# A change to a kernel

A Trainium2 kernel in raw Bass. Each change is traced through the code before it is run; then its result is given, and at the end why.

## The inputs

From the reference program:

~~~python
D_MODEL = 1024
BATCH = 1
SEQ = 512
DEPTH = 1
GRID_W = 64
PLE_DIM = 256
ATT_HEADS = 8
ATT_KV_HEADS = 2
HEAD_DIM = 128
Q_BLOCK = 128
ROPE_THETA = 10000.0
DN_HEADS = 8
DN_DK = 128
DN_DV = 128
CONV_K = 5
CHUNK = 64
EPS = 1e-6
ATT_W = ATT_HEADS * HEAD_DIM
KV_W = ATT_KV_HEADS * HEAD_DIM
DN_KW = DN_HEADS * DN_DK
DN_VW = DN_HEADS * DN_DV
IN_SIZES = (ATT_W, KV_W, KV_W, ATT_W,
            DN_KW, DN_KW, DN_VW, 2 * DN_HEADS, 2 * DN_HEADS, DN_VW,
            D_MODEL, D_MODEL)
IN_W = ATT_W + 2 * KV_W + ATT_W + 2 * DN_KW + DN_VW + 4 * DN_HEADS + DN_VW + 2 * D_MODEL
DEPTH_2 = 2
N_MIXERS = 2
SB_HEADS = 16
SB_HEAD_DIM = D_MODEL // SB_HEADS
DIFF_HEADS = 8
DIFF_HEAD_DIM = D_MODEL // (2 * DIFF_HEADS)
DIFF_V_DIM = 2 * DIFF_HEAD_DIM
ROPE_THETA_2 = 500000.0
ROT_DIM = DIFF_HEAD_DIM // 4
D_FF = -(-8 * D_MODEL // (3 * 256)) * 256
NEG_INF = -1e30
N_SB = (DEPTH_2 + 1) // 2
N_DIFF = DEPTH_2 // 2
_drawn_inputs = setup_inputs
def setup_inputs(seed=0):
    out = dict(first_inputs(seed))
    for name, value in second_inputs(seed + 1).items():
        if name != "x":
            out[name + "_2"] = value
    return out
def setup_inputs(seed=0):
    import zlib
    import numpy as np
    out = dict(_drawn_inputs(seed))
    spreads = {}
    factors = {'q_norm': 8.0,
     'k_norm': 8.0,
     'dn_norm': 3.491,
     'norm_post': 3.733,
     'ple_norm': 4.334,
     'attn_norm_2': 4.256,
     'q_norm_2': 8.0,
     'k_norm_2': 8.0,
     'lambda_q1_2': 4.366,
     'lambda_k1_2': 3.401,
     'lambda_q2_2': 3.251,
     'lambda_k2_2': 8.0,
     'sub_norm_2': 146.119,
     'ffn_norm_2': 4.393}
    for name, (base, spread) in spreads.items():
        noise = np.random.default_rng([zlib.crc32(name.encode()), seed]).standard_normal(out[name].shape)
        drawn = base * np.exp(spread * noise) if base else spread * noise
        out[name] = __import__('jax').numpy.asarray(drawn.astype(out[name].dtype))
    for name, factor in factors.items():
        out[name] = (out[name] * factor).astype(out[name].dtype)
    return out
~~~

## The kernel

This version passes the check below. Parts that the changes do not touch are left out, as marked.

~~~python
import math
from contextlib import ExitStack
import numpy as np
import concourse.bass as bass
from concourse import mybir
F32 = mybir.dt.float32
F32R = mybir.dt.float32r
I32 = mybir.dt.int32
ALU = mybir.AluOpType
ACT = mybir.ActivationFunctionType
AX_X = mybir.AxisListType.X
S = 512
# ... lines 13 to 25 left out
CONST_NAMES = ["ones", "ident", "blk64", "rot_b", "tri_u", "tri_l", "neg_tri_l", "neg_ones",
# ... lines 27 to 36 left out
PE_B, DV_B, AC_B, PO_B = 0.86, 0.69, 0.62, 1.25
# ... lines 38 to 49 left out
        self.kind, self.key, self.n = kind, key, n
# ... lines 51 to 53 left out
class Slots:
    def __init__(self, n):
        self.held, self.before, self.i = [False] * n, [None] * n, -1
    def ready(self):
        return not all(self.held)
    def take(self):
        n = len(self.held)
        i = next(j % n for j in range(self.i + 1, self.i + 1 + n) if not self.held[j % n])
        self.i, self.held[i] = i, True
        return i, self.before[i]
    def give(self, i, by):
        self.held[i], self.before[i] = False, by
# ... lines 66 to 69 left out
    def ready(self, n=1):
        return sum(not h and self.order.due(t) for h, t in zip(self.held, self.free_at)) >= n
    def take(self):
        i = min((i for i, h in enumerate(self.held) if not h), key=lambda i: self.free_at[i])
        self.held[i] = True
        b = self.ids[i]
        self.order.uses[b] += 1
        self.order.fills[b] += self.told
        u = Use(b, self.order.uses[b], self.order.fills[b])
        u.slot, u.t, u.home = i, self.free_at[i], self
        return u
    def give(self, u):
        self.held[u.slot] = False
        self.free_at[u.slot] = self.order.bank_free[u.b] = self.order.now
class Operand:
    def __init__(self, sem, hi, lo):
        self.sem, self.hi, self.lo = sem, hi, lo
        self.ready, self.seen, self.t = {}, set(), {}
class Order:
    def __init__(self):
        self.steps, self.at, self.count = [], {}, {}
        self.clock = {"PE": 0.0, "DV": 0.0, "AC": 0.0, "PO": 0.0, "DMA": 0.0}
# ... lines 92 to 94 left out
        self.now, self.margin, self.block = 0.0, MARGIN, 0
        self.pair_done, self.n_pair_marks, self.pair_t = {}, 0, {}
    def behind(self, *steps):
        self.now = max([self.now] + [s.t for s in steps if s])
    def due(self, t):
        return self.forced or t <= self.clock["PE"] - self.margin
    def add(self, kind, *key, cost=(), after=0.0, u=None):
        n = self.count[kind] = self.count.get(kind, 0) + 1
        st = Step(kind, key, n)
        self.steps.append(st)
        self.at[(kind,) + key] = st
        t = max(self.now, after)
        if u:
            st.u, t = u, max(t, u.t)
        if cost and cost[0][0] == "PE" and self.aside != (kind not in ("mul", "tok")):
            self.aside = not self.aside
            self.clock["PE"] += CHANGE
        for q, c in cost:
            t = self.clock[q] = max(self.clock[q], t + (HOP if cost[0][0] != "PE" or t > self.now else 0.0)) + c
            if q == "PE" and kind[:3] == "lv_":
                t += TAIL_32
        self.now = st.t = t
        return st
    def main(self, kind, *key, cost=(), after=0.0, u=None):
        self.now = self.clock["PE"]
        return self.add(kind, *key, cost=cost, after=after, u=u)
    def spawn(self, lane, gen):
        self.lanes.setdefault(lane, [[], 0.0, False, ""])[0].append(gen)
    def advance(self, lane):
        n = len(self.steps)
        self.now = max(lane[1], 0.0)
# ... lines 126 to 131 left out
        lane[1] = self.now
        return not lane[2]
    def step(self, force=False):
        moved = False
        names = sorted(self.lanes, key=lambda n: PRIORITY.get(n[:4], 3))
# ... lines 137 to 146 left out
    def runs(self, lane):
        return lane[0] and lane[1] <= self.clock["PE"] - self.margin and self.dry(lane, SLACK)
    def dry(self, lane, slack):
        return all(self.clock[q] <= self.clock["PE"] + slack for q in lane[3].split())
    def begins(self, lane):
        return max([lane[1]] + [self.clock[q] for q in lane[3].split() if q != "PE"])
    def drain(self, *names):
        n = 0
        while any(self.lanes[k][0] for k in (names or list(self.lanes)) if k in self.lanes):
# ... lines 156 to 172 left out
def arrange(o, n_pairs):
    main = Banks(o, [0, 1])
    def split(p, parts=range(4), half=None):
        if p >= n_pairs:
            return
        for a in parts:
            if half != 1:
                st = o.main("w_hi", p, a, cost=[("AC", AC_B)])
                st.after = o.pair_done.get(p - 2)
            if half != 0:
                o.pair_t[p] = o.main("w_lo", p, a, cost=[("DV", DV_B)], after=o.at["w_hi", p, a].t).t
                if a == 3 and p + 2 < n_pairs:
                    o.main("load", p + 2)
    def block(u, op, k, first, last, fine=True):
# ... lines 187 to 196 left out
        t = max(op.t.get(k, 0.0), u.t if first else 0.0, o.pair_t[p] if b == 0 else 0.0)
# ... lines 198 to 209 left out
    def gemm(op, K, done):
# ... lines 211 to 217 left out
        done(u)
        o.step()
    def gemm2(op, dones, banks=main):
        o.until(lambda: banks.ready(2))
        us = [banks.take() for _ in dones]
        o.clock["PE"] = max([o.clock["PE"]] + [u.t for u in us])
# ... lines 224 to 227 left out
        for u, done in zip(us, dones):
            done(u)
        o.step()
    def gemm_tok(op, done):
# ... lines 232 to 234 left out
        for tb in range(4):
# ... lines 236 to 239 left out
            o.clock["PE"] = max(o.clock["PE"], u.t, o.pair_t[p])
# ... lines 241 to 247 left out
            done(tb, u)
# ... lines 249 to 251 left out
    def low(op, k, kind, *key, then=None):
        t_hi = o.now
        def run():
            st = o.main(kind, *key, cost=[("DV", DV_B)], after=t_hi)
# ... lines 256 to 265 left out
        st = o.add(kind, *key, cost=cost, u=u)
# ... lines 267 to 270 left out
    raw_h, k_uses = Operand("u_lo", "u_h", "u_l"), []
    for a in range(4):
        o.clock["AC"] = max(o.clock["AC"], 6.0 + 2.1 * a)
        split(0, [a])
        for k in (2 * a, 2 * a + 1):
            st = o.main("u_x", k, cost=[("AC", AC_B), ("DV", DV_B)])
            raw_h.ready[k], raw_h.t[k] = ("u_lo", st.n), st.t
# ... lines 278 to 299 stand in the diff
        banked("ar_ss", key, cost=[("PE", PE_B), ("AC", AC_B), ("AC", AC_B)])
        o.behind(turned)
        yield "DV"
        o.add("ar_rot", key, cost=[("DV", DV_B), ("PO", PO_B)])
        yield "DV"
        iq, q_old = None, None
        if key[0] == "q":
            while not q_slots.ready():
                yield "DV"
            iq, q_old = q_slots.take()
# ... lines 310 to 322 stand in the diff
    us = [kbanks.take(), kbanks.take()]
    for k in range(KT):
        for u in us:
            block(u, raw_h, k, k == 0, k == KT - 1)
        if 2 <= k <= 5:
            o.main("norm_sq", k + 2, cost=[("AC", AC_B), ("DV", DV_B)])
    for u, key in zip(us, ("k0", "k1")):
# ... lines 330 to 334 left out
    o.pair_t[p] = o.at["w_lo", p, 0].t
    for tb in range(4):
        u = vbanks.take()
        o.clock["PE"] = max(o.clock["PE"], o.pair_t[p])
        for j in range(4):
            if (tb, j) == (2, 3):
                u_col = ring.take()
                o.main("h_col", cost=[("PE", 0.4)], u=u_col)
                ring.give(u_col)
            if (tb, j) == (1, 0):
                un = ring.take()
                t = o.main("norm", cost=[("PE", 0.9), ("AC", 1.3)], u=un).t
                ring.give(un)
                o.clock["DV"] = max(o.clock["DV"], t)
            st = o.main("tok", p, tb, j, cost=[("PE", 0.72)])
            st.u, st.op, st.p, st.tb, st.q, st.need = u, raw_h, p, tb, j, None
        u.t = o.clock["PE"]
        v_uses.append(u)
    t_pe, o.clock["PE"] = o.clock["PE"], t
    o.pair_done[p] = ("bank", u)
    o.block += 16
    for k in range(KT + 1):
        if k < KT:
            o.main("h_x", k, cost=[("DV", DV_B), ("AC", AC_B)])
        if k == 2:
            o.main("h_cp", cost=[("AC", 0.3)])
        if k in (4, 5, 6, 7):
            st = o.main("av_out", k - 4, cost=[("AC", 0.4)], after=v_uses[k - 4].t)
# ... lines 363 to 368 stand in the diff
        if k in (2, 4, 6, 8):
            split(p + 1, [k // 2 - 1], 1)
        if k:
# ... lines 372 to 381 stand in the diff
    u = ring.take()
# ... lines 383 to 389 stand in the diff
        u = scan_bank.take()
        o.add("gate_tr", cost=[("PE", 0.4)], u=u)
        scan_bank.give(u)
        yield "AC DV"
# ... lines 394 to 402 left out
        o.add("g_row", cost=[("DMA", 2.0)])
        t_row = o.now
        for d in range(2):
            o.now = t_row
            o.add("g_ld", 0, d, cost=[("DMA", 3.0)])
    o.spawn("decay", decay_lane())
    ua_slots, dz_slots = Slots(2), Slots(2)
    keep, work, acc, pads = Slots(2), Slots(1), Slots(2), Slots(4)
    kept, scan_last, ua_outs = {}, {}, [0, 0]
    taps, sigs = {"cv_kq": 0, "cv_v": 0}, {"cv_kq": 0, "cv_v": 0}
    def att_lane(hd):
        while ("ar_out", f"q{hd}") not in o.at:
            yield
        o.behind(o.at["ar_out", f"q{hd}"])
        iq, uo = o.at["ar_out", f"q{hd}"].iq, None
        for qb in range(5):
# ... lines 419 to 422 left out
            if qb > 1:
# ... lines 424 to 426 left out
                o.behind(o.at["at_t", hd, qb - 2])
                o.add("at_o", hd, qb - 2, cost=[("PE", 0.9)], u=uo)
            t = max(o.now, o.at["at_n", hd, qb - 1].t) if qb else o.now
            if qb:
                banked("at_t", hd, qb - 1, cost=[("PE", 0.45), ("AC", AC_B)])
                o.now = t
            if qb < 4:
                banked("at_s", hd, qb, cost=[("PE", PE_B), ("DV", DV_B), ("AC", AC_B)]).iq = iq
                yield "DV"
                o.add("at_n", hd, qb, cost=[("DV", 0.15), ("DV", 0.5)])
        o.behind(o.at["at_t", hd, 3])
# ... lines 438 to 440 left out
        q_slots.give(iq, o.at["at_s", hd, 3])
        while ("az_out", hd) not in o.at:
            yield "DV"
        o.behind(o.at["az_out", hd])
        st = o.add("at_m", hd, cost=[("DV", DV_B)])
        st.u, st.i = uo, o.at["az_out", hd].i
        ua_outs[st.i] += 1
        st.out_n = ua_outs[st.i]
        obank_att.give(uo)
        ua_slots.give(st.i, st)
    def silu_lane(kind, hd, u, i, old):
# ... lines 452 to 456 left out
        st = o.add(kind + "_out", hd, cost=[("DV", DV_B)])
        st.u, st.i = u, i
        main.give(u)
    def z_done(kind, hd, slots):
        def done(u):
            u.t = o.clock["PE"]
            i, old = slots.take()
            o.spawn("silu", silu_lane(kind, hd, u, i, old))
        return done
    def conv_done(i):
        def done(u):
# ... lines 468 to 471 left out
            o.spawn("con2" if i >= 16 else "conv", conv_lane(i, ip, st.t))
        return done
    def conv_lane(i, ip, t_in):
# ... lines 475 to 479 left out
        o.behind(a_old)
        lane = "cv_v" if what == "v" else "cv_kq"
        for j in range(5):
            st = o.add("cv_t", i, j, cost=[("DV", 0.8) if j else ("AC", AC_B)], after=t_in)
# ... lines 484 to 491 left out
        st = o.add("cv_act", i, cost=[("DV", DV_B)])
        st.ia, st.ip, st.lane, st.lane_n = ia, ip, lane, sigs[lane]
# ... lines 494 to 504 left out
        if what == "k":
# ... lines 506 to 508 left out
            o.behind(kept[hd][1])
        st = o.add("cv_sq", i, cost=[("AC", AC_B)])
        st.ia, st.ip = ia, ip
# ... lines 512 to 516 left out
        if what == "q" and hd:
            o.behind(o.at["pr_kk", hd - 1])
        st = banked("cv_r", i, cost=[("PE", PE_B), ("AC", AC_B), ("AC", AC_B)])
        st.ip = ip
        yield "DV"
        st = o.add("cv_n", i, cost=[("DV", DV_B)])
        st.ia, st.ip, st.hd, st.what = ia, ip, hd, what
        st.keep = kept[hd] if what == "k" else None
# ... lines 525 to 532 left out
    def prep_lane(hd):
# ... lines 534 to 539 left out
        o.behind(w_old, o.at["cv_n", hd], o.at["cv_n", 8 + hd])
        def add(kind, *key, cost, ring_=True, hold=False):
            st = banked(kind, *key, cost=cost, hold=hold) if ring_ else o.add(kind, *key, cost=cost)
            st.hd, st.keep, st.k_old, st.w_old = hd, ikeep, k_old, w_old
            return st
        for d in range(2):
            while ("g_ld", hd, d) not in o.at:
                yield
            o.behind(o.at["g_ld", hd, d])
            yield "DV"
            add("pr_g", hd, d, cost=[("AC", AC_B), ("DV", 4 * DV_S)], ring_=False)
            if hd < 7:
                t = o.now
                o.add("g_ld", hd + 1, d, cost=[("DMA", 4.0)])
                o.now = t
# ... lines 555 to 559 left out
        st = add("pr_kk", hd, cost=[("PE", 1.7), ("DV", 2 * DV_B), ("DV", 8 * DV_S), ("AC", 1.2)], hold=True)
        st.u2 = ring.take()
# ... lines 562 to 582 left out
        st = add("lv_p2", hd, cost=[("PE", 0.3), ("DV", 1.2)], hold=True)
        st.u2 = ring.take()
# ... lines 585 to 593 left out
        st = add("lv_q2", hd, cost=[("PE", 0.25), ("DV", 0.5)])
# ... lines 595 to 601 left out
        def add(kind, s, cost, banked_=True):
            st = banked(kind, hd, s, cost=cost, bank=scan_bank) if banked_ else o.add(kind, hd, s, cost=cost)
            st.hd, st.s, st.keep, st.ou = hd, s, ikeep, ou
            return st
# ... lines 606 to 632 left out
        st = o.add("on_a", hd, cost=[("AC", AC_B), ("AC", AC_B)])
        st.u = ou
# ... lines 635 to 639 left out
        st = banked("on_b", hd, cost=[("PE", PE_B), ("AC", AC_B), ("AC", AC_B), ("DV", DV_B), ("DV", DV_B)])
# ... lines 641 to 646 left out
        _, old = early.take()
# ... lines 648 to 655 left out
    def early_done(m):
        def done(u):
# ... lines 658 to 697 left out
        for which in ("ya", "yd"):
# ... lines 699 to 718 left out
        o.now = max(o.now, ld.t + 1.5)
        yield "AC"
        st = o.add("re_hi", which, k, cost=[("AC", AC_B)])
        st.i, st.ld = ld.i, ld
        yield "DV"
        st = o.add("re_lo", which, k, cost=[("DV", DV_B)])
        st.i = ld.i
        op = ya if which == "ya" else yd
        op.ready[k], op.t[k] = ("re_lo", st.n), st.t
# ... lines 728 to 748 left out
    def gate_done(which, m):
        def done(u):
# ... lines 751 to 755 left out
    for which in ("att", "dn"):
# ... lines 757 to 759 left out
    def ya_done(m):
        def done(u):
# ... lines 762 to 765 left out
    def yd_done(m):
        def done(u):
# ... lines 768 to 789 left out
        st = o.main("sq", name, k, cost=[("AC", AC_B)])
        st.src, st.k, st.name, st.first, st.i, st.adder = src, k, name, n == 0, n % 2, None
        st.old, st.last = s["free"][n % 2], s["add"] or ("sq", st.n)
# ... lines 793 to 801 left out
        st = o.main("rstd", name, cost=[("PE", PE_B), ("AC", AC_B), ("AC", AC_B)])
        st.u, st.name, st.last, st.tail = banks.take(), name, sums[name]["add"], sums[name]["tail"]
        banks.give(st.u)
        return st
    def y_done(m):
        def done(u):
# ... lines 808 to 816 left out
    def e_done(m):
        def done(u):
# ... lines 819 to 822 left out
    h.ready, h.seen = {}, set()
# ... lines 824 to 841 left out
    def z_done(m):
        def done(u):
# ... lines 844 to 861 left out
    h.ready, h.seen = {}, set()
    def feed(name, k):
        st = o.main("fd", name, k, cost=[("AC", AC_B)])
        st.k, st.name = k, name
# ... lines 866 to 892 left out
    def vproj(layer, j):
# ... lines 894 to 898 left out
        def done(tb, u):
# ... lines 900 to 904 left out
        while not all(key in o.at for key in ready):
# ... lines 906 to 910 left out
        st = o.add("os_lo", name, k, cost=[("DV", DV_B)])
        op.ready[k], op.t[k] = ("os_lo", st.n), st.t
    def out_proj(op, name):
# ... lines 914 to 919 left out
        def done(m):
# ... lines 921 to 933 left out
    def ffn(layer):
# ... lines 935 to 938 left out
        def g_done(k, half):
            def done(u):
# ... lines 941 to 948 left out
        def u_done(k, half):
            def done(u):
# ... lines 951 to 958 left out
        for half in range(2):
# ... lines 960 to 964 left out
            def d_done(m, half=half):
                def done(u):
# ... lines 967 to 980 left out
    qk, su, sp, wt = Slots(3), [Slots(1), Slots(1)], Slots(3), Slots(2)
# ... lines 982 to 984 left out
        while m not in qk_of:
# ... lines 986 to 1004 left out
        while m not in qk_of:
# ... lines 1006 to 1036 left out
        st = o.add("st_out", m, cost=[("DV", 0.6)])
        st.u = uo
# ... lines 1039 to 1046 left out
        iqk, old = qk.take()
# ... lines 1048 to 1086 left out
    qk, rope_tmp = Slots(3), Slots(2)
# ... lines 1088 to 1091 left out
    def rope2_lane(which, m, u, iqk, old):
        while not rope_tmp.ready():
            yield "DV"
        i, t_old = rope_tmp.take()
        o.behind(t_old)
        st = o.add("br_in", which, m, cost=[("DV", DV_B), ("AC", AC_B)], after=u.t)
        st.u, st.which, st.old, st.i = u, which, t_old, i
# ... lines 1099 to 1102 left out
        banked("br_rot", which, m, cost=[("PE", PE_B), ("DV", DV_B)]).i = i
# ... lines 1104 to 1108 left out
        st = o.add("br_out", which, m, cost=[("DV", DV_B), ("DV", DV_B)])
        st.which, st.iqk, st.old, st.i = which, iqk, old, i
        rope_tmp.give(i, st)
    def score_lane(m):
# ... lines 1113 to 1118 left out
        for qb in range(4):
# ... lines 1120 to 1123 left out
            o.now = 0.0
            o.behind(o.at["br_out", "q", m], o.at["br_out", "k", m], p_old)
# ... lines 1126 to 1129 left out
            o.spawn(f"dft{m % 2}", mix_lane(m, qb, ip, iat, at_old, iqk))
            yield "DV"
    def mix_lane(m, qb, ip, iat, at_old, iqk):
        f = (qb + 1) / 4
        o.behind(o.at["df_s", m, qb])
        yield "DV"
        st = o.add("df_p", m, qb, cost=[("DV", 0.15), ("DV", 0.15), ("DV", 0.15 + 0.3 * f), ("DV", 0.15 + 0.54 * f)])
        st.ip = ip
# ... lines 1138 to 1141 left out
        st = banked("df_t", m, qb, cost=[("PE", 0.11 * (qb + 1)), (engine, 0.2 + 0.5 * f)])
        st.ip, st.iat, st.old = ip, iat, at_old
# ... lines 1144 to 1151 left out
        o.behind(on_old)
        yield "AC PE"
        st = banked("df_o", m, cost=[("PE", 2.2), ("AC", AC_B), ("AC", AC_B)], bank=obk)
        st.iat, st.old = iat, on_old
# ... lines 1156 to 1161 left out
        st = o.add("df_out", m, cost=[("DV", DV_B)])
        on_slot.give(0, st)
    ob = Operand("os_lo", "ob_h", "ob_l")
    for m in range(KT):
        o.spawn("score", score_lane(m))
        behind = [("df_out", m)] + [("br_out", "k", 7)] * (m > 3) + [("v_out", 1, 3, 3)] * (m == 7)
        o.spawn("split", split_lane("ob", ob, m, behind))
    for m in range(KT):
        o.until(qk.ready)
        iqk, old = qk.take()
        qk_of[m] = iqk
        for which in "qk":
            def done(u, which=which, m=m, iqk=iqk, old=old):
                u.t = o.clock["PE"]
                if not m and which == "q":
                    rstd("attn1", ring)
                o.spawn("rop" + which, rope2_lane(which, m, u, iqk, old))
            gemm(h, KT, done)
# ... lines 1180 to 1183 left out
def build(nc, wstream, wba, consts, vecs, cossin, pos, xT, pT, outT):
# ... lines 1185 to 1187 left out
    steps, at = order.steps, order.at
    ctx = ExitStack()
    with ctx:
# ... lines 1191 to 1193 left out
        def sem(name):
            if name not in named:
                named[name] = ctx.enter_context(nc.semaphore(name))
            return named[name]
        filled = [sem(f"filled{b}") for b in range(8)]
# ... lines 1199 to 1205 left out
        with nc.sbuf_tensor("arena", [128, NA, S], F32) as arena:
            pass
        arena_r = sb("arena_r", [128, NA, S], F32R)
        with nc.sbuf_tensor("pad", [128, 2, S], F32) as pad:
            pass
        pad_r = sb("pad_r", [128, 2, S], F32R)
        with nc.sbuf_tensor("GS", [128, 2, S], F32) as GS:
            pass
        GS_r = sb("GS_r", [128, 2, S], F32R)
        with nc.sbuf_tensor("on_t", [128, 2, S], F32) as on_t:
            pass
        on_r = sb("on_r", [128, 2, S], F32R)
        with nc.sbuf_tensor("rv", [128, 2, 2, 128], F32) as rv:
            pass
        rv_r = sb("rv_r", [128, S], F32R)
        st = sb("st", [128, 2, 2, 128])
# ... lines 1222 to 1228 left out
        psum = [ps[:, i, :] for i in range(8)]
# ... lines 1230 to 1233 left out
        def A(i, n=None):
            return arena[:, i, :] if n is None else arena[:, i:i + n, :]
        def R(i):
            return arena_r[:, i, :]
        C = {n: cst[:, i, :] for i, n in enumerate(CONST_NAMES)}
# ... lines 1239 to 1263 left out
        wb = A(38, 2).rearrange("p a b -> p (a b)")
# ... lines 1265 to 1272 left out
        sq_acc, sq_tmp, h_rs, h_tmp, k_in = A(22), (A(23), A(24), A(20), A(26)), A(25), (A(20), A(26)), (A(23), A(24))
        HI["yd_l"] = [R(17)] + [R(35 + k) for k in range(6)] + [R(8)]
        HI["oa_h"] = [pad_r[:, 0, :], pad_r[:, 1, :], on_r[:, 0, :], on_r[:, 1, :]] + [R(34 + k) for k in range(4)]
        HI["ob_h"] = [GS_r[:, 0, :], GS_r[:, 1, :], rv_r[:, :]] + [R(i) for i in (39, 20, 21, 22)] + [HI["hh"][7]]
# ... lines 1277 to 1282 stand in the diff
                   for i in range(2)]
        B_of, G_of, TM = [A(18), A(19)], [A(20), on_t[:, 1, :]], A(21)
        TA, M64 = n64(TM[:, 0:256]), n64(TM[:, 256:512])
        (hB, hM), (hC0, hC1), (hT, hX) = ((n32(A(i)[:, 0:256]), n32(A(i)[:, 256:512])) for i in (22, 23, 24))
        hC, q_tile, acc_of, dz_of = (hC0, hC1), A(25), [A(38), X[1]], [A(26), A(40)]
        pad_of, on_o, on_e = [pad[:, 0, :], pad[:, 1, :], X[2], X[4]], A(39), on_t[:, 0, :]
        er_of = [on_t[:, 0, :], on_t[:, 1, :]]
        gate_of = {"att": [X[k] for k in (7, 4, 2, 1, 6, 5, 3, 0)], "dn": [A(27 + k) for k in range(KT)]}
        stage_of = {"ya": [A(26), A(35), A(36)], "yd": [A(26), on_t[:, 0, :], on_t[:, 1, :]]}
        pin, y_, e_ = A(18, 2), [A(9 + i) for i in range(8)], [A(i) for i in range(8)]
        z_of = [A(38), A(39)]
        SQ = {"y": (A(35), [A(36), A(37)], A(40)), "z": (A(35), [A(36), A(37)], A(40)),
              "attn0": (None, [A(35), A(36), A(37)], A(40)), "ffn0": (A(26), [A(27), A(28)], A(29)),
              "attn1": (A(39), [A(27), A(28)], A(40)), "ffn1": (A(26), [A(27), A(28)], A(29))}
        v8, o8 = wide(0, 8), [A(8 + i) for i in range(8)]
        qk_of = [(A(16), A(17)), (A(18), A(19)), (A(38), A(39))]
        sp_of, wt_of, su_of = ([A(i, 2) for i in ids] for ids in ((20, 22, 24), (26, 28), (30, 32)))
        cos2, sin2, cosk = A(37), A(38), st[:, :, :, :].rearrange("p a b n -> p (a b n)")
        rot_of = {"q": C["lev01"], "k": C["lev23"]}
        qk2_of = [(A(16), A(17)), (A(18), A(19)), (A(23), A(24))]
        br_tmp = [(A(20), A(21), A(22)), (pad[:, 0, :], pad[:, 1, :], on_t[:, 0, :])]
        pp_of, at_of = [A(25, 2), A(27, 2)], [A(29, 4), A(33, 4)]
        f_sl, f_pr = [A(22), A(23)], [A(24), A(25)]
# ... lines 1306 to 1312 left out
        X01 = [A(9 * i + 3, 2).rearrange("p d (c n) -> p d c n", c=4) for i in range(2)]
        B01 = A(18, 2).rearrange("p d (c n) -> p d c n", c=4)
# ... lines 1315 to 1318 left out
        def level_mask(s):
            a = 64 * (s % 2)
            m = C[("lev01", "lev23", "lev4i")[s // 2]][:, a:a + 64].rearrange("p (d n) -> p d n", d=2)
# ... lines 1322 to 1329 left out
        def ar_in_done(name):
            if name[0] == "k":
                return sem("ar_in"), int(name[1]) + 1
            u = at["ar_in", name].u
# ... lines 1334 to 1340 left out
        class Waits:
            def __init__(self, engine):
                self.engine, self.seen = engine, {}
            def wait_ge(self, s, n):
                if self.seen.get(id(s), 0) < n:
                    self.seen[id(s)] = n
                    self.engine.wait_ge(s, n)
        def sync(sp):
# ... lines 1349 to 1358 left out
            sp.dma_start(A(36, 2), cossin).then_inc(sem("ld_rest"), 16)
            for q in steps:
                if q.kind == "load":
                    p = q.key[0]
                    sp.wait_ge(sem("w_lo"), 4 * (p - 1))
                    sp.dma_start(raw[:, p % 2, :], wstream[p]).then_inc(sem(f"ld_w{p % 2}"), 16)
                elif q.kind == "at_m":
                    hd = q.key[0]
                    sp.wait_ge(drained[q.u.b], q.u.n)
# ... lines 1368 to 1376 stand in the diff
                    sp.dma_start(spill3[:, m, :], X[7]).then_inc(sem("eg_out"), 16)
                elif q.kind == "eg_ld":
                    m = q.key[0]
                    if m == 0:
# ... lines 1381 to 1423 left out
                elif q.kind == "trig_load":
                    u = at["xo", "ffn0", 1, 7].u
                    sp.wait_ge(drained[u.b], u.n)
                    sp.dma_start(A(32).bitcast(I32), pos).then_inc(sem("ld_pos"), 16)
# ... lines 1428 to 1433 left out
        def tensor(pe):
            w = Waits(pe)
            def mm(out, lhsT, rhs, start, stop):
                return pe.matmul(out, lhsT, rhs, start=start, stop=stop, skip_group_check=True)
            def tr(out, in_):
                return pe.transpose(out, in_, C["ident"])
            w.wait_ge(sem("ld_vec"), 32)
            for q in steps:
                kind = q.kind
                if kind == "mul":
# ... lines 1444 to 1446 left out
                    if q.p in (0, 2) and q.j == 0:
                        w.wait_ge(sem("w_lo"), 4 * q.p + q.b // 4 + 1)
                    elif q.b == 0 and q.j == 0:
                        w.wait_ge(sem("w_lo"), 4 * (q.p + 1))
# ... lines 1451 to 1464 left out
                elif kind == "tok":
# ... lines 1466 to 1468 left out
                    if q.q == 0 and q.tb == 0:
                        w.wait_ge(sem("w_lo"), 4 * (q.p + 1))
# ... lines 1471 to 1483 left out
                elif kind == "norm":
                    w.wait_ge(sem("norm_add"), 7)
                    mm(psum[q.u.b][:, :], C["ones"], sq_acc, True, True).then_inc(filled[q.u.b], 1)
                elif kind == "h_col":
                    w.wait_ge(sem("norm_rs"), 1)
                    for tb in range(4):
                        i = mm(psum[q.u.b][:, tb:tb + 1], h_rs[:, tb * 128:tb * 128 + 128], C["ident"][:, 0:1], tb == 0,
                               tb == 3)
                    i.then_inc(filled[q.u.b], 1)
                elif kind == "ar_ss":
                    u = q.u
# ... lines 1495 to 1501 stand in the diff
                        w.wait_ge(drained[q.u.b], q.u.n - 1)
                    o = psum[q.u.b][0:32, :]
                    for k in range(KT):
# ... lines 1505 to 1509 left out
                elif kind == "gate_tr":
                    t = at["gate_mm",].u
# ... lines 1512 to 1514 left out
                    rows = A(40)[0:32, :]
                    for tb in range(4):
                        i = pe.transpose(psum[q.u.b][:, tb * 32:tb * 32 + 32], rows[:, tb * 128:tb * 128 + 128],
                                         C["ident"][0:32, 0:32])
                    i.then_inc(filled[q.u.b], 1)
                elif kind == "gate_cum":
# ... lines 1521 to 1523 left out
                    for tb in range(4):
                        mm(cum[:, tb, 0:8], C["tri_u"], g3(graw)[:, tb, 0:8], tb == 0, False)
                        mm(cum[:, tb, 8:16], C["tri_l"], g3(graw)[:, tb, 8:16], False, False)
                    mm(b[:, 128:192], C["ones"], graw, False, True).then_inc(filled[q.u.b], 1)
# ... lines 1528 to 1551 left out
                elif kind == "at_o":
# ... lines 1553 to 1557 left out
                    if q.n == 1:
                        for j in range(4):
                            t = at["av_out", j].u
# ... lines 1561 to 1566 left out
                elif kind == "cv_r":
# ... lines 1568 to 1571 left out
                    mm(psum[u.b][:, :], C["ones"], pad_of[q.ip], True, True).then_inc(filled[u.b], 1)
# ... lines 1573 to 1721 left out
                elif kind == "on_b":
# ... lines 1723 to 1727 left out
                    mm(psum[u.b][:, :], C["ones"], on_e, True, True).then_inc(filled[u.b], 1)
                elif kind == "rstd" and q.last:
                    u, (acc, tmp, _) = q.u, SQ[q.name]
# ... lines 1731 to 1733 left out
                    i = mm(psum[u.b][:, :], C["ones"], acc, True, not q.tail)
                    if q.tail:
                        w.wait_ge(sem("sq"), q.tail.n)
                        i = mm(psum[u.b][:, :], C["ones"], tmp[q.tail.i], False, True)
                    i.then_inc(filled[u.b], 1)
                elif kind == "sq_mm":
# ... lines 1740 to 1743 left out
                    i = mm(psum[u.b][:, :], C["ones"], SQ["attn0"][1][q.i], k == 0, k == 7)
                    i.then_inc(filled[u.b] if k == 7 else sem("sq_mm"), 1)
                elif kind == "rs_col":
                    u, rs = q.u, SQ[f"attn{q.key[0]}"][2]
# ... lines 1748 to 1750 left out
                    for tb in range(4):
                        i = mm(psum[u.b][:, tb:tb + 1], rs[:, tb * 128:tb * 128 + 128], C["ident"][:, 0:1], tb == 0,
# ... lines 1753 to 1769 left out
                elif kind == "st_w":
# ... lines 1771 to 1777 left out
                    for b in range(2):
                        i = mm(psum[u.b + b][:, 0:n], C["neg_tri_l"], sp[:, b, 0:n], False, kb == 3)
                    if kb < 3:
                        w.wait_ge(sem("st_sum"), at["st_su", m, kb + 1].n)
                        for b in range(2):
                            i = mm(psum[u.b + b][:, 128:n], C["neg_ones"], su_of[m % 2][:, b, kb * 128 + 128:S], False,
# ... lines 1784 to 1809 left out
                elif kind == "br_ss":
# ... lines 1811 to 1814 left out
                    mm(psum[u.b][:, :], C["blk64"], br_tmp[q.i][1], True, True).then_inc(filled[u.b], 1)
# ... lines 1816 to 1853 left out
                elif kind == "df_n":
# ... lines 1855 to 1859 left out
                    mm(psum[u.b][:, :], C["ones"], er_of[1], True, True).then_inc(filled[u.b], 1)
        def vector(dve):
# ... lines 1862 to 1868 left out
            dve.tensor_copy(ident_r[:, :], C["ident"]).then_inc(sem("setup"), 1)
# ... lines 1870 to 1873 left out
            for q in steps:
                kind = q.kind
                if kind == "w_lo":
                    p, a = q.key
                    c = slice(a * 512, a * 512 + 512)
                    w.wait_ge(sem("w_hi"), at["w_hi", p, a].n)
                    tt(spl[:, p % 2, 1, c], raw[:, p % 2, c], spl[:, p % 2, 0, c].bitcast(F32), ALU.subtract) \
                        .then_inc(sem("w_lo"), 1)
# ... lines 1882 to 1888 left out
                elif kind == "u_x":
# ... lines 1890 to 1893 left out
                elif kind == "h_x":
# ... lines 1895 to 1904 left out
                elif kind == "ar_k":
# ... lines 1906 to 1908 left out
                elif kind == "h_set":
                    ts(qw, V("q_norm"), 128.0 ** -0.5, None, ALU.mult).then_inc(sem("setup"), 1)
                    w.wait_ge(sem("ld_rest"), 48)
                    dve.tensor_copy(wb_hi, wb_raw).then_inc(sem("setup"), 1)
                    dve.tensor_copy(mask_r[:, 0:128], C["neg_ge"]).then_inc(sem("setup"), 1)
                    dve.tensor_copy(mask_r[:, 128:130], C["neg64"][:, 0:2]).then_inc(sem("setup"), 1)
# ... lines 1915 to 1925 stand in the diff
                    w.wait_ge(sem("ar_sum"), q.n)
                    w.wait_ge(sem("ar_rs"), at["ar_ss", name].n)
                    if q.q_old:
                        full(q.q_old.u)
                    dst = q_of[q.iq] if name[0] == "q" else kT[int(name[1])]
                    tt(dst, t_, rs, ALU.mult).then_inc(sem("ar_out"), 1)
                elif kind == "gate_mm":
                    full(q.u)
                    tt(A(40)[0:32, :], psum[q.u.b][0:32, :], h_rs[0:32, :], ALU.mult).then_inc(drained[q.u.b], 1)
# ... lines 1935 to 2035 left out
                elif kind == "lv_0":
                    w.wait_ge(sem("lv_c"), 4 * q.hd + 1)
                    tt(hX, C["lev4i"][:, 64:96].unsqueeze(1).to_broadcast([128, 8, 32]), hC0, ALU.subtract) \
# ... lines 2039 to 2048 left out
                        w.wait_ge(sem("dn_zero"), 1)
# ... lines 2050 to 2141 left out
                elif kind == "sq" and q.adder == "sq_dve":
                    acc, tmp, _ = SQ[q.name]
                    w.wait_ge(sem("sq"), q.n)
                    w.wait_ge(sem(q.last[0]), q.last[1])
                    tt(acc, acc, tmp[q.i], ALU.add).then_inc(sem("sq_dve"), 1)
# ... lines 2147 to 2226 left out
                elif kind == "trig_a":
                    w.wait_ge(sem("ld_pos"), 16)
                    dve.tensor_copy(A(33), A(32).bitcast(I32)).then_inc(trig.sem, trig.up())
                    w.wait_ge(trig.sem, trig.n)
                    ts(A(33), A(33), V("invf"), None, ALU.mult).then_inc(trig.sem, trig.up())
                elif kind == "trig_b":
                    i, j = q.key
                    kq, dst, quarter = ((A(34), sin2, 0.0), (A(35), cos2, 0.25))[i]
                    w.wait_ge(trig.sem, trig.n)
                    if j == 0:
                        ts(kq, A(33), 1.0 / TWO_PI, quarter, ALU.mult, ALU.add).then_inc(trig.sem, trig.up())
                        w.wait_ge(trig.sem, trig.n)
                        ts(kq, kq, MAGIC, None, ALU.add).then_inc(trig.sem, trig.up())
                    elif j == 1:
                        ts(kq, kq, MAGIC, None, ALU.subtract).then_inc(trig.sem, trig.up())
                        w.wait_ge(trig.sem, trig.n)
                        stt(out=dst, in0=kq, scalar=-PI_A, in1=A(33), op0=ALU.mult, op1=ALU.add) \
# ... lines 2244 to 2255 left out
                elif kind == "lambda":
                    kk = A(34)
# ... lines 2258 to 2271 left out
                    ts(rot_of["q"], C["rot_b"], q2w, None, ALU.mult).then_inc(sem("rope_c"), 1)
                    ts(rot_of["k"], C["rot_b"], V("k2"), None, ALU.mult).then_inc(sem("rope_c"), 1)
# ... lines 2274 to 2283 left out
                elif kind == "br_out":
                    t_, rs, r_ = br_tmp[q.i]
                    w.wait_ge(sem("br_cos"), at[("br_rot",) + q.key].n)
                    empty(at[("br_rot",) + q.key].u)
                    tt(t_, t_, r_, ALU.add).then_inc(sem("br_sum"), 1)
# ... lines 2289 to 2292 left out
                    tt(qk2_of[q.iqk][q.which == "k"], t_, rs, ALU.mult).then_inc(sem("br_out"), 1)
# ... lines 2294 to 2326 left out
        def scalar(act):
# ... lines 2328 to 2343 left out
            def rstd_of(u, out, n, width=S):
                full(u)
                f(out, psum[u.b][:, 0:width], ACT.Ln, scale=1.0 / n, bias=eps).then_inc(drained[u.b], 1)
                empty(u)
                return f(out, out, ACT.Exp, scale=-0.5)
# ... lines 2349 to 2370 left out
            for q in steps:
                kind = q.kind
                if kind == "w_hi":
# ... lines 2374 to 2383 left out
                    copy(spl[:, p % 2, 0, c], raw[:, p % 2, c]).then_inc(sem("w_hi"), 1)
# ... lines 2385 to 2389 left out
                elif kind == "u_x":
# ... lines 2391 to 2394 left out
                elif kind == "norm":
                    w.wait_ge(sem("setup"), 2)
                    rstd_of(q.u, h_rs, 1024).then_inc(sem("norm_rs"), 1)
                elif kind == "h_cp":
                    u = at["h_col",].u
                    full(u)
                    copy(rs_col, psum[u.b][:, 0:4]).then_inc(drained[u.b], 1)
                elif kind == "h_x":
# ... lines 2403 to 2405 left out
                elif kind == "av_out":
                    tb = q.key[0]
                    full(q.u)
                    empty(at["h_col",].u)
# ... lines 2410 to 2420 stand in the diff
                    t_, r_, rs = ar_tmp
                    name = q.key[0]
                    full(q.u)
                    if q.old:
                        w.wait_ge(sem("ar_out"), q.old.n)
                    if q.n == 3:
                        w.wait_ge(sem("setup"), 3)
# ... lines 2428 to 2434 stand in the diff
                    full(u)
                    f(g3(beta), db, ACT.Exp, scale=-1.0).then_inc(sem("gate_eb"), 1)
                    empty(u)
# ... lines 2438 to 2484 left out
                elif kind == "cv_r":
                    rstd_of(q.u, pad_of[q.ip], 1).then_inc(sem("cv_rs"), 1)
# ... lines 2487 to 2512 left out
                        w.wait_ge(sem("dn_zero"), 1)
# ... lines 2514 to 2542 left out
                elif kind == "on_b":
                    rstd_of(q.u, on_e, 128).then_inc(sem("on_rs"), 1)
# ... lines 2545 to 2555 left out
                elif kind == "re_hi":
# ... lines 2557 to 2563 left out
                    w.wait_ge(sem(f"re_ld{q.i}"), 16 * ((q.ld.n - 1) // 3 + 1))
# ... lines 2565 to 2592 left out
                elif kind == "sq":
                    acc, tmp, _ = SQ[q.name]
# ... lines 2595 to 2607 left out
                    f(acc if acc is not None and q.first else tmp[q.i], src, ACT.Square).then_inc(sem("sq"), 1)
                elif kind == "rstd":
                    rstd_of(q.u, SQ[q.name][2], 1024).then_inc(sem("rstd"), 1)
# ... lines 2611 to 2679 left out
                elif kind == "br_ss":
                    rstd_of(q.u, br_tmp[q.i][1], 64).then_inc(sem("br_rs"), 1)
# ... lines 2682 to 2705 left out
                elif kind == "df_n":
                    rstd_of(q.u, er_of[1], 128).then_inc(sem("df_rs"), 1)
        def gpsimd(po):
            w = Waits(po)
            tt = po.tensor_tensor
            for a in [K[n] for K in keep_of for n in ("X0", "X1")] + [TM[:, 0:256]]:
                i = po.memset(a, 0.0)
            i.then_inc(sem("dn_zero"), 1)
            w.wait_ge(sem("ld_rest"), 48)
# ... lines 2715 to 2722 stand in the diff
                    LG, K, e0, D = G_of[d], keep_of[q.keep], (d * 8 + hd) * 4, B_of[d]
                    w.wait_ge(sem("pr_eg"), at["pr_g", hd, d].n)
                    if q.k_old:
# ... lines 2726 to 2730 left out
                    tt(g4(D), g4(D), bc4(C["tri_u" if d == 0 else "tri_l"]), ALU.mult).then_inc(sem("pr_ld"), 1)
# ... lines 2732 to 2756 left out
                elif kind == "sq" and q.adder == "sq_pool":
                    acc, tmp, _ = SQ[q.name]
                    w.wait_ge(sem("sq"), q.n)
                    w.wait_ge(sem(q.last[0]), q.last[1])
                    tt(acc, acc, tmp[q.i], ALU.add).then_inc(sem("sq_pool"), 1)
                elif kind == "st_p":
                    sp = sp_of[at[("st_z",) + q.key].isp][:, :, 0:128]
                    w.wait_ge(sem("st_sp"), q.n)
                    tt(sp, sp, C["strict_u"].unsqueeze(1).to_broadcast([128, 2, 128]), ALU.mult) \
# ... lines 2766 to 2777 left out
                elif kind == "br_rot":
# ... lines 2779 to 2782 left out
                    t_ = br_tmp[q.i][0]
                    tt(t_, t_, cos2 if q.key[0] == "q" else cosk, ALU.mult).then_inc(sem("br_cos"), 1)
# ... lines 2785 to 2790 left out
def shape_constants():
# ... lines 2792 to 2794 left out
    m = {"ident": one(r == c), "ones": np.ones((128, 128), np.float32), "blk64": one(r // 64 == c // 64),
         "rot_b": one((c == r + 8) & (r % 64 < 8)) - one((r == c + 8) & (c % 64 < 8)),
         "tri_u": one(r <= c), "tri_l": one(r >= c), "neg_tri_l": -one(r >= c),
         "neg_ones": -np.ones((128, 128), np.float32), "strict_u": one(r < c), "neg_ge": -1e30 * one(r >= c),
# ... lines 2799 to 2818 left out
def lay_out(a):
    out = []
    blocks = []
    def fm(w, c0, n=1, k0=0, k1=None):
        k1 = w.shape[0] // 128 if k1 is None else k1
        for m in range(n):
            for k in range(k0, k1):
# ... lines 2826 to 2859 left out
    for i in range(2):
# ... lines 2861 to 2869 left out
        for k0, k1 in ((0, OUT_FIRST), (OUT_FIRST, 8)):
            fm(a["w_out_2"][i], 0, 8, k0, k1)
# ... lines 2872 to 2889 left out
    for name, key in (("q_norm", "q_norm"), ("k_norm", "k_norm"), ("dn_norm", "dn_norm"), ("sub_norm", "sub_norm_2")):
        put(name, a[key][0][:, None])
    for name, key in (("q2", "q_norm_2"), ("k2", "k_norm_2")):
# ... lines 2893 to 2896 left out
    for name, key in (("lq1", "lambda_q1_2"), ("lk1", "lambda_k1_2"), ("lq2", "lambda_q2_2"), ("lk2", "lambda_k2_2")):
# ... lines 2898 to 2903 left out
def kernel(**inputs):
    import concourse.bacc as _bacc
    from concourse.bass_utils import run_bass_kernel_spmd as _run
    a = {k: np.asarray(v) for k, v in inputs.items()}
# ... lines 2908 to 2925 left out
~~~

## The check

Each version is built for the chip and then run in the instruction-level simulator with its race detector on. The run must end, and the outputs must be finite and agree with the reference within bounds. A version can fail by a data race, a semaphore race, a deadlock, NaN or inf, wrong values, a read of memory that it has not written, or a refusal by the build. The simulator fills memory that was never written with NaN and refuses most reads of bytes that still belong to an earlier tile.

## Change 1, to the kernel above

~~~diff
--- before.py
+++ after.py
@@ -278,22 +278,28 @@
         for k in range(2 * a - 4, 2 * a - 2):
             if k >= 0:
                 o.main("norm_sq", k, cost=[("AC", AC_B), ("DV", DV_B)])
-    rope_tmp, q_slots = Slots(1), Slots(2)
-    def rope_lane(key, u):
-        while key[0] == "k" and ("ar_k", key) not in o.at:
-            yield
-        yield "AC"
-        while not rope_tmp.ready():
-            yield "AC"
-        i, old = rope_tmp.take()
+    rope_tmp, k1_tmp, q_slots = Slots(1), Slots(1), Slots(2)
+    rope_tmp.n = k1_tmp.n = 0
+    def rope_in(key, u):
+        tmp = k1_tmp if key == "k1" else rope_tmp
+        tmp.taken, old = tmp.take()
         o.behind(old)
         st = o.add("ar_in", key, cost=[("AC", AC_B), ("AC", AC_B)], after=u.t)
         st.u, st.old = u, old
+        t_in, turned = o.now, o.add("ar_dma", key, cost=[("DMA", 4.0)])
+        tmp.n += 1
+        turned.u, turned.done = u, ("ar_dma1" if key == "k1" else "ar_dma", 32 * tmp.n)
+        o.now = t_in
+    def rope_lane(key, u):
+        tmp = k1_tmp if key == "k1" else rope_tmp
         if key[0] == "q":
+            yield "AC"
+            while not tmp.ready():
+                yield "AC"
+            rope_in(key, u)
             u.home.give(u)
-        t_in, turned = o.now, o.add("ar_dma", key, cost=[("DMA", 4.0)])
-        turned.u = u
-        o.now = t_in
+        i, turned = tmp.taken, o.at["ar_dma", key]
+        o.behind(o.at["ar_in", key])
         yield "PE"
         while not ring.ready():
             yield "PE"
@@ -310,13 +316,13 @@
             o.behind(q_old)
         st = o.add("ar_out", key, cost=[("DV", DV_B), ("DV", DV_B)])
         st.iq, st.q_old = iq, q_old
-        rope_tmp.give(i, st)
+        tmp.give(i, st)
     def a_rope(key):
         def done(u):
             u.t = o.clock["PE"]
             if key[0] == "k":
                 k_uses.append(u)
-            o.spawn("rope", rope_lane(key, u))
+            o.spawn("rope1" if key == "k1" else "rope", rope_lane(key, u))
         return done
     kbanks = Banks(o, [side[3], side[4]])
     o.pair_t[0] = o.at["w_lo", 0, 0].t
@@ -363,6 +369,14 @@
             st.u = v_uses[k - 4]
             vbanks.give(st.u)
         if k == 1:
+            for i, u in enumerate(k_uses):
+                st = o.main("ar_k", f"k{i}", cost=[("DV", DV_B)])
+                st.u = u
+                kbanks.give(u)
+        if k in (2, 3):
+            o.now = o.at["ar_k", f"k{k - 2}"].t
+            rope_in(f"k{k - 2}", k_uses[k - 2])
+        if k == 2:
             o.main("h_set", cost=[("DV", 1.2)])
         if k in (1, 3, 5, 7):
             split(p + 1, [k // 2], 0)
@@ -372,10 +386,6 @@
             st = o.main("h_low", k - 1, cost=[("DV", DV_B)], after=o.at["h_x", k - 1].t)
             h.ready[k - 1], h.t[k - 1] = ("h_lo", st.n), st.t
     o.pair_t[p + 1] = o.at["w_lo", p + 1, 0].t
-    for i, u in enumerate(k_uses):
-        st = o.main("ar_k", f"k{i}", cost=[("DV", DV_B)])
-        st.u = u
-        kbanks.give(u)
     ring.held[0], ring.free_at[0] = False, o.bank_free[side[0]]
     main.free_at, obank.free_at = [o.bank_free[b] for b in main.ids], [o.bank_free[side[5]]]
     o.clock["PE"] = t_pe
@@ -383,7 +393,6 @@
     o.main("gate_mm", cost=[("PE", 5.6), ("DV", 0.7)], u=u)
     ring.give(u)
     obank_att, scan_bank = Banks(o, [side[3]]), Banks(o, [side[4]])
-    print({k: round(v, 1) for k, v in o.clock.items()}, [(k, round(v.t, 1)) for k, v in o.at.items() if k[0] in ("u_x", "norm", "h_x", "ar_k", "gate_mm", "av_out", "h_col","w_hi","w_lo","ld")])
     def decay_lane():
         o.behind(o.at["gate_mm",])
         yield "PE"
@@ -1277,6 +1286,7 @@
         for name in ("oa", "ob"):
             HI[name + "_l"] = [R(8 + k) for k in range(KT)]
         kT, vtok, q_of, ar_tmp = [A(27), A(28)], wide(29, 2), [A(31), A(32)], (A(33), A(34), A(35))
+        tmp_of = {"k1": (A(21), A(22), A(32))}
         cosA, sinA = A(36), A(37)
         att_p, att_pt, ua = X[0], X[3].rearrange("p (k q) -> p k q", k=4), X[5:7]
         keep_of = [{n: A(9 * i + j) for j, n in enumerate(("k", "v", "kt", "X0", "X1", "AT0", "AT1", "qe0", "qe1"))}
@@ -1368,9 +1378,10 @@
                     sp.dma_start(spill[:, hd, :], ua[q.i]).then_inc(sem(f"ua_out{q.i}"), 16)
                 elif q.kind == "ar_dma":
                     sp.wait_ge(*ar_in_done(q.key[0]))
-                    t_, r_ = ar_tmp[0:2]
-                    sp.dma_start(r_[0:128:2, :], t_[1:128:2, :]).then_inc(sem("ar_dma"), 16)
-                    sp.dma_start(r_[1:128:2, :], t_[0:128:2, :]).then_inc(sem("ar_dma"), 16)
+                    t_, r_ = tmp_of.get(q.key[0], ar_tmp)[0:2]
+                    turn_sem = sem(at["ar_dma", q.key[0]].done[0])
+                    sp.dma_start(r_[0:128:2, :], t_[1:128:2, :]).then_inc(turn_sem, 16)
+                    sp.dma_start(r_[1:128:2, :], t_[0:128:2, :]).then_inc(turn_sem, 16)
                 elif q.kind == "eg_out":
                     m = q.key[0]
                     sp.wait_ge(sem("eg_sig"), 2 * (m + 1))
@@ -1495,7 +1506,7 @@
                     if u.n > 1:
                         w.wait_ge(drained[u.b], u.n - 1)
                     w.wait_ge(*ar_in_done(q.key[0]))
-                    mm(psum[u.b][:, :], C["ones"], ar_tmp[2], True, True).then_inc(filled[u.b], 1)
+                    mm(psum[u.b][:, :], C["ones"], tmp_of.get(q.key[0], ar_tmp)[2], True, True).then_inc(filled[u.b], 1)
                 elif kind == "gate_mm":
                     w.wait_ge(sem("setup"), 7)
                     if q.u.n > 1:
@@ -1915,11 +1926,12 @@
                     w.wait_ge(sem("setup"), 4)
                     tt(wb_lo, wb_raw, wb_hi.bitcast(F32), ALU.subtract).then_inc(sem("setup"), 1)
                 elif kind == "ar_rot":
-                    w.wait_ge(sem("ar_dma"), 32 * q.n)
-                    tt(ar_tmp[1], ar_tmp[1], sinA, ALU.mult).then_inc(sem("ar_sin"), 1)
+                    done, r_ = at["ar_dma", q.key[0]].done, tmp_of.get(q.key[0], ar_tmp)[1]
+                    w.wait_ge(sem(done[0]), done[1])
+                    tt(r_, r_, sinA, ALU.mult).then_inc(sem("ar_sin"), 1)
                 elif kind == "ar_out":
                     name = q.key[0]
-                    t_, r_, rs = ar_tmp
+                    t_, r_, rs = tmp_of.get(name, ar_tmp)
                     w.wait_ge(sem("ar_cos"), at["ar_rot", name].n)
                     w.wait_ge(sem("ar_sin"), at["ar_rot", name].n)
                     tt(t_, t_, r_, ALU.add).then_inc(sem("ar_sum"), 1)
@@ -2410,11 +2422,11 @@
                     f(vtok[:, tb, :], psum[q.u.b][:, 0:256], ACT.Identity, scale=rs_col[:, tb:tb + 1]) \
                         .then_inc(drained[q.u.b], 1)
                 elif kind == "ar_in" and q.key[0][0] == "k":
-                    t_, r_, rs = ar_tmp
                     i = int(q.key[0][1])
                     empty(q.u)
                     if q.old:
                         w.wait_ge(sem("ar_out"), q.old.n)
+                    t_, r_, rs = tmp_of.get(q.key[0], ar_tmp)
                     f(rs, k_in[i], ACT.Square)
                     f(t_, k_in[i], ACT.Identity, scale=V("k_norm")).then_inc(sem("ar_in"), 1)
                 elif kind == "ar_in":
@@ -2428,7 +2440,7 @@
                     f(rs, psum[q.u.b][:, :], ACT.Square)
                     f(t_, psum[q.u.b][:, :], ACT.Identity, scale=qw).then_inc(drained[q.u.b], 1)
                 elif kind == "ar_ss":
-                    rstd_of(q.u, ar_tmp[2], 128).then_inc(sem("ar_rs"), 1)
+                    rstd_of(q.u, tmp_of.get(q.key[0], ar_tmp)[2], 128).then_inc(sem("ar_rs"), 1)
                 elif kind == "gate_act":
                     u = at["gate_tr",].u
                     db = psum[u.b][:, 0:128].rearrange("p (t n) -> p t n", t=4)[:, :, 0:16]
@@ -2715,8 +2727,8 @@
             for q in steps:
                 kind = q.kind
                 if kind == "ar_rot":
-                    t_ = ar_tmp[0]
-                    w.wait_ge(sem("ar_dma"), 32 * q.n)
+                    done, t_ = at["ar_dma", q.key[0]].done, tmp_of.get(q.key[0], ar_tmp)[0]
+                    w.wait_ge(sem(done[0]), done[1])
                     tt(t_, t_, cosA, ALU.mult).then_inc(sem("ar_cos"), 1)
                 elif kind == "pr_e":
                     hd, d = q.key
~~~

### Trace

1. Hunks in order.
- Slots: `k1_tmp` is added. `rope_in` holds the slot take, `ar_in` and `ar_dma`, and records `turned.done` (semaphore name and value). The rope lane for k starts after those steps.
- `a_rope`: k1 gets its own lane, "rope1".
- `h_x` loop: `ar_k` for k0 and k1 moves to k==1, `rope_in` goes to k==2 and 3, and `h_set` moves to k==2.
- The late `ar_k` loop and a print are removed.
- Buffers: `tmp_of = {"k1": (A(21), A(22), A(32))}`, in the order t_, r_, rs.
- Sync: the k1 turn DMAs increment `ar_dma1`.
- PE `ar_ss`, DVE `ar_rot`/`ar_out`, ACT `ar_in`/`ar_ss` and Pool `ar_rot` pick their buffers, and the two `ar_rot` handlers their semaphore, by key.

2. Does the k lane find its steps? It now reads `tmp.taken` and `o.at["ar_dma", key]` with no guard. The generators are only spawned in `done`; their bodies run on a lane advance. The printed lines between that point and `rope_in` at k==3 use `o.main` and `split`, which call no `o.step`. Lines 330 to 334 are left out. On the printed code k0's and k1's steps exist before any lane runs.

3. Do the semaphore counts hold? `rope_tmp.n` goes 1 for k0 and 2 for q0, giving `ar_dma` 32 and 64. k1 gets `ar_dma1` 32. SP issues two DMAs of +16 each per key, and each wait asks for the full total. q0's `ar_in` waits for k0's `ar_out` through `old`, and that consumed the k0 DMAs, so q0's turn cannot fill the wait for 32. `ar_in_done` gives k0 1 and k1 2, matching ACT's order. `ar_sin` and `ar_cos` are waited by the step number of `ar_rot`, and both engines walk the same step list. These values agree.

4. Does the moved `ar_k` find its inputs? `k_in` is A(23), A(24), earlier `sq_tmp`. The `norm` matmul waits `norm_add` 7 before `h_rs` is made; the DVE lines of `ar_k` (1906 to 1908) are left out. ACT's `ar_in` for k calls `empty(q.u)`, so it follows the DVE write of `k_in`. That read order is closed by `empty(q.u)`.

5. A(22), new r_ for k1, was `sq_acc`. PE reads it in `norm`, ACT's `rstd_of(q.u, h_rs, 1024)` follows through `filled`, and k1's `ar_in` stands later on ACT. SP waits for `ar_in` 2 before writing A(22). The last read precedes the DMA write through that chain.

6. A(32), new rs for k1, is also `q_of[1]`. That slot is first written by q1's `ar_out` on DVE. k1's `ar_out` reads it on DVE too. Which comes first depends on lane scheduling, and lane "rope1" runs beside "rope". q1 needs k0's and q0's passes through `rope_tmp` first, so k1 being earlier is likely; the priorities are partly hidden. No failure follows from the printed lines.

7. A(21), new t_ for k1. Who else writes it? `TM = A(21)`, and Pool opens with
`for a in [K[n] for K in keep_of for n in ("X0", "X1")] + [TM[:, 0:256]]: i = po.memset(a, 0.0)`, then `i.then_inc(sem("dn_zero"), 1)`.
So Pool writes A(21)[:, 0:256], and `dn_zero` reports it. ACT's k1 `ar_in` writes all 512 columns of A(21): `f(t_, k_in[i], ACT.Identity, scale=V("k_norm"))`. What orders the two?
- Its own waits are `empty(q.u)`, a DVE drain, and `if q.old: w.wait_ge(sem("ar_out"), ...)`. `k1_tmp` is fresh, so `q.old` is None and no second wait is emitted.
- Printed `dn_zero` waits are one on DVE after `lv_0` in the handler text and one on ACT at line 2512, between `cv_r` and `on_b`. They belong to delta-net preparation handlers, which run after the first gemms.

8. Could an indirect chain from Pool reach ACT earlier? Steps before `ar_in` k1 are `w_hi`, `w_lo`, `load`, `u_x`, `norm_sq`, `norm`, `mul`/`tok`, `h_col`, `h_x`, `h_cp`, `av_out`, `ar_k` and `h_set`. Their costs name PE, AC and DV only. Pool's preamble is printed whole: the memsets, `dn_zero`, then `ld_rest`. Pool's first shown step is `ar_rot`. k0's `ar_rot` is added by its lane, after `rope_in("k1")`, so no `ar_cos` stands between. `setup` also comes from DVE: h_set waits for 4 after qw and wb_hi, so two increments precede them, and the Pool preamble has none. No printed edge orders memset before ACT's write. The Trainium skill states that engines run in parallel and synchronise only through semaphores, and that unsynchronised access to the same memory is a hazard. Bytes A(21)[:, 0:256] are written by Pool and ACT unordered.

9. Was this race present before? k0 and k1 both used `ar_tmp`, A(33) to A(35), which no memset touches. It arrives with `tmp_of`.

10. Does the content matter too? `TA = n64(TM[:, 0:256])` is pre-zeroed once, which suggests later writers fill only some blocks of it. k1's rotated key would leave nonzero values in the rest, giving wrong products in the block inverse. The writers in the left-out `lv_` handlers are not shown, so this second fault is probable and comes later in the run.

11. Other new sharing: k1's t_ on Pool and DVE follows `ar_dma1` 32. The DMA reads of t_ are complete at that count, before Pool multiplies it. `ar_ss` reads rs after `ar_in` 2. These close.

12. Weighing: the unordered Pool memset against ACT's write of A(21) does not depend on a schedule and is met at k1's `ar_in`, early in the run. Destroyed zeros in TM would show only in delta-net values afterwards. The forecast is that the race detector stops this version on A(21).

Verdict before the run: it fails with a data race (chance of passing: 7 in 100).

### Result

The version failed with a data race.

~~~text
RaceCondition: Single-core race (core 0)
WRITE(arena) without proper synchronization with prior op WRITE(arena) which is Pool instruction #9, but this WRITE is only synchronized with Pool instructions through #4.
Prior Instruction I-20974 :  PL Memset out=[dt.float32@arena_set+10752:[[20992, 128], [1, 256]]] mode=Const constant=0  update:S[dn_zero]++1
Current Instruction I-17710 : ACT Activation out=[dt.float32@arena_set+10752:[[20992, 128], [1, 512]]] in=[dt.float32@arena_set+12288:[[20992, 128], [1, 512]], 0, dt.float32@vec_set+57:[[471, 128], [1, 1]], 0] func=ActivationFunctionType.Identity  update:S[ar_in]++1
~~~

## Trying a fix

Step 7 found this fault: Pool instruction #9 is the memset of `TM[:, 0:256]`, and I-17710 is ACT's k1 `ar_in` write of A(21). As step 10 warns, ordering alone loses the zeros; the memset must follow k1's `ar_out` and precede `dn_zero`.

~~~diff
--- before.py
+++ after.py
@@ -2721,7 +2721,6 @@
             w = Waits(po)
             tt = po.tensor_tensor
-            for a in [K[n] for K in keep_of for n in ("X0", "X1")] + [TM[:, 0:256]]:
-                i = po.memset(a, 0.0)
-            i.then_inc(sem("dn_zero"), 1)
+            for a in [K[n] for K in keep_of for n in ("X0", "X1")]:
+                po.memset(a, 0.0)
             w.wait_ge(sem("ld_rest"), 48)
             for q in steps:
@@ -2731,4 +2730,7 @@
                     w.wait_ge(sem(done[0]), done[1])
                     tt(t_, t_, cosA, ALU.mult).then_inc(sem("ar_cos"), 1)
+                elif kind == "ar_out" and q.key[0] == "k1":
+                    w.wait_ge(sem("ar_out"), q.n)
+                    po.memset(TM[:, 0:256], 0.0).then_inc(sem("dn_zero"), 1)
                 elif kind == "pr_e":
                     hd, d = q.key
~~~

DVE's last read of A(21) raises `ar_out`, Pool then zeroes the half tile, and the one `dn_zero` increment still covers the earlier memsets in Pool's order. Pool's own k1 `ar_rot` stands before this step. A deadlock would need a `dn_zero` waiter listed before k1's `ar_out`, which is unlikely. Hidden users of A(21), A(22) or A(32) are the larger risk, but the new wait probably suffices. Chance of passing: 77 in 100.

The patched version passed the check.

The run confirms that the wait on `ar_out` and the later memset close the reported race, and the version was not run on a chip. The patch cures the fault: the zeros are written after k1's last use. Pool's queue now stands at that step until DVE finishes, and the `dn_zero` signal for `X0` and `X1` comes later too. "the memset must follow k1's `ar_out`" holds while `A(21)` stays k1's t_; a t_ in a slot that no start-up memset writes would need no such order.

## Why change 1 failed

The deciding rule, from the Trainium skill's overview, is that engines synchronise only through semaphores, so a semaphore path has to order two engines' writes to the same bytes. Before the change k0 and k1 shared `ar_tmp`, which no memset touches, and the printed waits on `dn_zero` stood in later delta-net handlers.

On a chip the memset probably finishes long before, since nothing delays it, but nothing guarantees that. Even in that order, the key overwrites zeros in `TM[:, 0:256]` that are written only once in the printed lines. Harm is likely (not run), though the code that relies on those zeros is mostly left out.

The trace in hindsight. Steps 7 and 8 decided it: they name the memset, the columns, the ACT write and the missing `dn_zero` wait, and the message bears them out. Three details are false, and none changes the outcome. Step 8's list of steps before k1's `ar_in` omits `h_low` and k0's own `ar_in` and `ar_dma`, and `ar_dma` has a DMA cost, so the costs are not only PE, AC and DV; none of these names Pool. The same list includes `av_out`, but the first `av_out` is added at k==4, after k1's `ar_in` at k==3. Step 7 puts ACT's `dn_zero` wait at line 2512, but it stands just after the left-out lines 2487 to 2512, at 2513.

Step 10, the lost zeros, rests on left-out `lv_` handlers and was not run. The patched version removes that danger as well, because it writes the zeros after k1's `ar_out`. Step 6 left the order of k1's rs and q1's output in `A(32)` open. The patched version keeps `A(32)` and the semaphore counts of step 3, and the simulator raised no objection to either. Step 2 rested partly on left-out lines.

To carry over. When a temporary is moved to another arena slot to let work start earlier, list every alias of that slot, start-up memsets included, and find what orders each with the new first write, which between two engines must be a path through semaphores. Also check whether the slot holds contents, such as zeros written once, that a later reader expects to survive.
